# A change to a kernel

A Trainium2 kernel in Tile for eight cores. Each change is traced through the code before it is run; then its result is given, and at the end why.

## The inputs

From the reference program:

~~~python
D_MODEL = 2048
BATCH = 1
SEQ = 256
DEPTH = 1
HEAD_DIM = 128
N_HEADS = D_MODEL // HEAD_DIM
H_A = N_HEADS // 2
H_B = N_HEADS - H_A
D_A = H_A * HEAD_DIM
D_B = H_B * HEAD_DIM
D_PROJ = 3 * D_A + 3 * D_B + H_B
DILATED_PATTERNS = ((128, 1), (512, 4), (2048, 16))
NUM_BUCKETS = 32
MAX_DISTANCE = 2048
FOX_BLOCK = 128
D_FF = ((8 * D_MODEL // 3 + 127) // 128) * 128
RMS_EPS = 1e-6
NEG_INF = -1e30
ATTN_SCALE = HEAD_DIM ** -0.5
kernel_name = "hybrid_dilated_fox_macaron"
_drawn_inputs = setup_float32
def setup_float32(seed: int = 0) -> dict:
    key = jax.random.key(0)
    ks = jax.random.split(key, 17)
    f32 = jnp.float32
    def gain(k, shape):
        return (1.0 + 0.02 * jax.random.normal(k, shape)).astype(f32)
    x = jax.random.normal(ks[0], (BATCH, SEQ, D_MODEL), f32)
    ffn1_norm = gain(ks[1], (DEPTH, D_MODEL))
    ffn1_w_in = jax.random.normal(ks[2], (DEPTH, D_MODEL, 2 * D_FF), f32) * D_MODEL ** -0.5
    ffn1_w_out = jax.random.normal(ks[3], (DEPTH, D_FF, D_MODEL), f32) * D_FF ** -0.5
    mix_norm = gain(ks[4], (DEPTH, D_MODEL))
    w_in = jax.random.normal(ks[5], (DEPTH, D_MODEL, D_PROJ), f32) * D_MODEL ** -0.5
    q_norm_a = gain(ks[6], (DEPTH, HEAD_DIM))
    k_norm_a = gain(ks[7], (DEPTH, HEAD_DIM))
    q_norm_b = gain(ks[8], (DEPTH, HEAD_DIM))
    k_norm_b = gain(ks[9], (DEPTH, HEAD_DIM))
    forget_bias = (jnp.linspace(1.0, 4.0, H_B, dtype=f32)[None, :]
                   + 0.1 * jax.random.normal(ks[10], (DEPTH, H_B), f32))
    rel_bias_table = 0.5 * jax.random.normal(ks[11], (NUM_BUCKETS, H_A), f32)
    w_out = jax.random.normal(ks[12], (DEPTH, D_A + D_B, D_MODEL), f32) * (D_A + D_B) ** -0.5
    ffn2_norm = gain(ks[13], (DEPTH, D_MODEL))
    ffn2_w_in = jax.random.normal(ks[14], (DEPTH, D_MODEL, 2 * D_FF), f32) * D_MODEL ** -0.5
    ffn2_w_out = jax.random.normal(ks[15], (DEPTH, D_FF, D_MODEL), f32) * D_FF ** -0.5
    return {"x": x, "ffn1_norm": ffn1_norm, "ffn1_w_in": ffn1_w_in, "ffn1_w_out": ffn1_w_out,
            "mix_norm": mix_norm, "w_in": w_in, "q_norm_a": q_norm_a, "k_norm_a": k_norm_a,
            "q_norm_b": q_norm_b, "k_norm_b": k_norm_b, "forget_bias": forget_bias,
            "rel_bias_table": rel_bias_table, "w_out": w_out, "ffn2_norm": ffn2_norm,
            "ffn2_w_in": ffn2_w_in, "ffn2_w_out": ffn2_w_out}
def setup_float32(seed=0):
    import zlib
    import numpy as np
    out = dict(_drawn_inputs(seed))
    spreads = {}
    factors = {'ffn1_norm': 6.069,
     'mix_norm': 6.224,
     'q_norm_a': 8.0,
     'k_norm_a': 8.0,
     'q_norm_b': 8.0,
     'k_norm_b': 8.0,
     'ffn2_norm': 7.337}
    for name, (base, spread) in spreads.items():
        noise = np.random.default_rng([zlib.crc32(name.encode()), seed]).standard_normal(out[name].shape)
        drawn = base * np.exp(spread * noise) if base else spread * noise
        out[name] = __import__('jax').numpy.asarray(drawn.astype(out[name].dtype))
    for name, factor in factors.items():
        out[name] = (out[name] * factor).astype(out[name].dtype)
    return out
def setup_inputs():
    return {k: jnp.asarray(v).astype(jnp.bfloat16) for k, v in setup_float32(0).items()}
~~~

## The kernel

This version passes the check below. Lines that stand in the diff are not repeated here, as marked.

~~~python
import math
import numpy as np
import concourse.bass as bass
from concourse import mybir
BF = mybir.dt.bfloat16
FH = mybir.dt.float16
F32 = mybir.dt.float32
ACT = mybir.ActivationFunctionType
ALU = mybir.AluOpType
AX = mybir.AxisListType
D = 2048
FF = 5504
FS = FF // 8
EPS = 1e-6
NEG = -1e30
SCALE = 128 ** -0.5
GROUPS = [list(range(8))]
def input_shard_spec():
    return {}
def _bucket_table():
    d = np.arange(256)
    x = np.log(np.maximum(d.astype(np.float32), np.float32(1.0)) / np.float32(16)) / np.float32(math.log(128.0))
# ... lines 23 to 32 stand in the diff
    dist = 255 - u
    ok = (dist >= 0) & (dist < 256)
    dd = np.clip(dist, 0, 255)
    cnt = (dd <= 128).astype(np.int64) + (dd % 4 == 0) + (dd % 16 == 0)
    live = ok & (cnt > 0)
    t[0, :, 0:384] = np.where(live, np.log(np.maximum(cnt, 1)), NEG)[None]
    t[1, :, 0:384] = np.where(ok, 0.0, NEG)[None]
    for b in range(32):
        t[0, b, 384:768] = live & (bucket[dd] == b)
    t[1, :, 768:772] = 1.0
    return c, t
def kernel(tc, ins, outs):
    nc = tc.nc
    out = outs[0]
    cdat, tdat = _consts()
    cst_d = nc.inline_tensor(cdat, name="cst")
    typ_d = nc.inline_tensor(tdat, name="typ")
    skew_d = nc.dram_tensor("skew", (2, 128 * 384 + 512), F32, kind="Internal")
    ET = mybir.EngineType
    with tc.sbuf_pool(name="wpool", bufs=1) as wp, tc.sbuf_pool(name="work", bufs=1) as wk, \
            tc.psum_pool(name="ps", bufs=8) as pp, \
            tc.manual_schedule(engines={ET.PE, ET.Activation, ET.DVE, ET.Pool, ET.SP}):
        nc.scalar.preload_act_table_set("silu_and_others")
        pid = nc.sync.partition_id()
        typ = pid // 4
        hp = pid % 4
# ... lines 59 to 94 stand in the diff
                    for gu in range(2):
# ... lines 96 to 173 stand in the diff
            inc = cc.remote_dma_broadcast_einops(dst[:], src[:], remote_sem=s, **kw)
            cc.wait_inc(s, inc, acquire=[dst[:]])
        def norm_send(cc, xns, g, dst):
            n = len(xns)
            ss = wk.tile([128, n], F32, name="ss", tag=f"ss{n}", bufs=2)
            for i, xn in enumerate(xns):
                sq = wk.tile([128, 256], F32, name="sq", tag="sqrow")
                nc.scalar.activation(sq[:], xn, ACT.Square, accum_out=ss[:, i:i + 1])
            yield
# ... lines 183 to 190 stand in the diff
                nc.vector.scalar_tensor_tensor(hh[:], xn, rs[:, i:i + 1], g[:], ALU.mult, ALU.mult)
                hhs.append(hh)
            yield
            pt = psum(FH)
            for i, hh in enumerate(hhs):
                for fh in range(2):
                    nc.tensor.transpose(pt[:, (i * 2 + fh) * 128:(i * 2 + fh + 1) * 128],
                                        hh[:, fh * 128:(fh + 1) * 128], idh[:])
            sd = wk.tile([128, n * 256], FH, name="sd", tag=f"sd{n}")
            for i in range(n):
                nc.vector.tensor_copy(
                    sd[:, i * 256:(i + 1) * 256].rearrange("p (c h t) -> p h t c", c=8, h=2),
                    pt[:, i * 256:(i + 1) * 256].rearrange("p (h t c) -> p h t c", h=2, c=8))
            bcast(cc, dst, sd, repeat="R p f -> S p R f")
            yield
        def reduce(rcv, idn, xprev, dst):
            ps = psum()
            for r in range(8):
                nc.tensor.matmul(ps[:, 0:256], idn[:], rcv[:, r, :], start=(r == 0), stop=(r == 7))
            nc.vector.tensor_tensor(dst, ps[:, 0:256], xprev, ALU.add)
        def chain(cc, rcv, idn, xprev, dst, g, ag):
            reduce(rcv, idn, xprev, dst)
            yield from norm_send(cc, [dst], g, ag)
        evn = [0]
        def evac(dst, src):
            evn[0] += 1
            if evn[0] % 2:
                nc.scalar.copy(dst, src)
            else:
                nc.vector.tensor_copy(dst, src)
        def swig(hid, j0, nj, ts, gate, up):
            nt = ts.stop - ts.start
            sg = wk.tile([128, nj, nt], F32, name="sg", tag="sg", bufs=2)
            nc.scalar.activation(sg[:], gate, ACT.Silu)
            nc.vector.tensor_tensor(hid[:, j0:j0 + nj, ts], sg[:], up, ALU.mult)
        def tail(hid, ts, ps_t):
            sg = wk.tile([48, 128], F32, name="sgt", tag="sgt")
            up = wk.tile([48, 128], F32, name="upt", tag="upt")
# ... lines 229 to 240 stand in the diff
                if i == len(cols) - 1:
                    if g < 2:
                        swig(hid, g * 2, 2, ts, b0[:, 0:256].rearrange("p (j t) -> p j t", j=2),
                             b0[:, 256:512].rearrange("p (j t) -> p j t", j=2))
                    else:
                        swig(hid, 4, 1, ts, b0[:, 0:128].unsqueeze(1), b0[:, 128:256].unsqueeze(1))
                        tail(hid, ts, b0[:, 256:384])
                yield
        def in_group_wide(w, g, rhs, hid):
            bs = [psum(), psum()]
            for k in range(16):
                for gu in range(2):
                    for a in range(2):
                        nc.tensor.matmul(bs[gu][:, a * 256:(a + 1) * 256],
                                         w[:, k, gu, g * 256 + a * 128:g * 256 + a * 128 + 128], rhs(k),
                                         start=(k == 0 and a == 0), stop=(k == 15), skip_group_check=True)
            swig(hid, g * 2, 2, slice(0, 256), bs[0][:].rearrange("p (j t) -> p j t", j=2),
                 bs[1][:].rearrange("p (j t) -> p j t", j=2))
        def partial(cc, lhs, w, nj, dst):
            snd = wk.tile([128, D], BF, name="snd", bufs=2)
            for n in range(4):
                ps = psum()
                for j in range(nj):
                    nc.tensor.matmul(ps[:], lhs(j), w[:, j, n * 512:(n + 1) * 512],
                                     start=(j == 0), stop=(j == nj - 1))
                evac(snd[:, n * 512:(n + 1) * 512], ps[:])
                if n == 3:
                    bcast(cc, dst, snd, rearrange="R (S t) (c f) -> S (t c) R f", sizes={"t": 16, "f": 256})
                yield
        def drain(g):
            for _ in g:
                pass
        def go(g, n=1):
            for _ in range(n):
                next(g, None)
        x1 = [wp.tile([128, 256], F32, name=f"x1{h}") for h in range(2)]
# ... lines 277 to 352 stand in the diff
                for i in range(2):
                    nc.vector.scalar_tensor_tensor(
                        qkT[h][:, 2 * i:2 * i + 2, :].rearrange("p a b -> p (a b)"),
# ... lines 356 to 374 stand in the diff
                for i in range(2):
# ... lines 376 to 385 stand in the diff
                nm = wk.tile([128, 2], F32, name="nm")
                nc.vector.tensor_reduce(nm[:], lg[:], AX.X, ALU.max, negate=True)
                pr = wk.tile([128, 2, nk], BF, name="pr", tag=f"pr{h}")
                den = wk.tile([128, 2], F32, name="den")
# ... lines 390 to 396 stand in the diff
                    nc.vector.tensor_scalar_mul(pn[:, i, :], pr[:, i, :], den[:, i:i + 1])
                yield
                pt2 = psum(BF)
                for i in range(2):
                    for kb in range(h + 1):
                        o = (i * (h + 1) + kb) * 128
                        nc.tensor.transpose(pt2[:, o:o + 128], pn[:, i, kb * 128:(kb + 1) * 128], idb[:])
                pT = wk.tile([128, 2 * nk], BF, name="pT", tag=f"pT{h}")
                nc.vector.tensor_copy(pT[:], pt2[:, 0:2 * nk])
                yield
                po = psum()
                for i in range(2):
                    for kb in range(h + 1):
                        o = (i * (h + 1) + kb) * 128
                        nc.tensor.matmul(po[:, i * 128:(i + 1) * 128], vv[kb][:, i, :], pT[:, o:o + 128],
                                         start=(kb == 0), stop=(kb == h))
                mx = wk.tile([128, 2, 128], BF, name="mx")
                nc.scalar.copy(mx[:].rearrange("p a b -> p (a b)"), po[:, 0:256])
                yield
# ... lines 416 to 453 stand in the diff
            rc2 = [wp.tile([128, 8, 256], BF, name=f"rc2{h}", tag=f"rc0{h}") for h in range(2)]
# ... lines 455 to 478 stand in the diff
                bcast(cc, fin[h], res, repeat="R p f -> S p R f")
# ... lines 480 to 487 stand in the diff
~~~

## The check

Each version is built for the chip and then run in the instruction-level simulator with its race detector on. The run must end, and the outputs must be finite and agree with the reference within bounds. A version can fail by a data race, a semaphore race, a deadlock, NaN or inf, wrong values, a read of memory that it has not written, or a refusal by the build. The simulator fills memory that was never written with NaN and refuses most reads of bytes that still belong to an earlier tile. Tile gives a tile its slot at its first write; tiles of one tag take their slots in the order in which the code first writes them, while other ready work may be reordered; a deadlock over slots is found when the kernel is built. The race detector takes semaphore waits and drains, with what follows from them, as order. Queue order serves between TensorE's matmuls and transposes, except in the row-tile case below; on another engine it does not order a compute instruction's write after an earlier compute instruction's read, whatever the distance. It also counts as data races, when nothing orders them, two engines on one PSUM bank and 32-partition quadrant, reads included; two matmuls from different row tiles of one tiling mode into one bank and quadrant; and two Pool instructions in which different Q7 cores both read or both write the same 16 partitions, the cores being counted from each operand's start partition. A wait on an engine's compute instruction covers its earlier compute instructions. Most reads of SBUF or PSUM bytes last written under another tensor's name are refused, padding included.

## Change 1, to the kernel above

~~~diff
--- before.py
+++ after.py
@@ -23,10 +23,12 @@
     large = np.minimum(16 + (x * np.float32(16)).astype(np.int32), 31)
     return np.where(d < 16, d, large)
 def _consts():
-    c = np.zeros((128, 256), np.float32)
+    c = np.zeros((128, 512), np.float32)
     i = np.arange(128)
     c[:, 0:128] = np.eye(128)
     c[:, 128:256] = (i[:, None] // 8 == i[None, :] // 8) / D
+    c[:, 256:384] = i[:, None] <= i[None, :]
+    c[:, 384:512] = -1.0 * (i[:, None] > i[None, :])
     bucket = _bucket_table()
     t = np.zeros((2, 128, 772), np.float32)
     u = np.arange(384)
@@ -59,36 +61,41 @@
         def psum(dt=F32):
             return pp.tile([128, 512 if dt == F32 else 1024], dt, name="ps", tag="ps")
         flight = []
-        WINDOW = 4
+        WINDOW = [4]
         def wload(dst, src):
             i = nc.sync.dma_start(out=dst, in_=src)
-            if len(flight) >= WINDOW:
-                tc.add_manual_dep(i.ins, flight[-WINDOW].ins.name,
+            if len(flight) >= WINDOW[0]:
+                tc.add_manual_dep(i.ins, flight[-WINDOW[0]].ins.name,
                                   mybir.DependencyInfo(mybir.DependencyClass.Sync, mybir.DependencyReason.DATA),
                                   reason="bound the queue")
             flight.append(i)
         def sload(dst, src):
             nc.sync.dma_start(out=dst, in_=src)
-        xo = wp.tile([128, 2, 256], BF, name="xo")
+        gpid = nc.gpsimd.partition_id()
+        gtyp = gpid // 4
+        ghp = gpid % 4
         xs = ins["x"][0]
+        xf = wp.tile([128, 2, D], BF, name="xf", tag="xf")
         for h in range(2):
-            sload(xo[:, h, :], xs[bass.ds(pid * 16 + h * 128, 16), :].rearrange("t (c f) -> (t c) f", f=256))
-        cst = wp.tile([128, 256], F32, name="cst_s")
-        sload(cst[:], cst_d[:, :])
+            for c in range(2):
+                sload(xf[:, h, c * 1024:(c + 1) * 1024], xs[h * 128:(h + 1) * 128, c * 1024:(c + 1) * 1024])
+        cst = wp.tile([128, 512], F32, name="cst_s")
+        nc.scalar.dma_start(out=cst[:], in_=cst_d[:, :])
+        g1r = wp.tile([16, 128], BF, name="g1r")
+        nc.scalar.dma_start(out=g1r[:], in_=ins["ffn1_norm"][0].rearrange("(k p) -> k p", p=128))
         def own_gain(key):
             t = wp.tile([128, 256], BF, name="g_" + key)
             src = ins[key]
             sload(t[:], bass.AP(src.tensor if hasattr(src, "tensor") else src, 0, [[0, 16], [256, 8], [1, 256]]))
             return t
-        g1 = own_gain("ffn1_norm")
-        wt = wp.tile([128, 16, 2, 64], BF, name="wt1")
-        wt2 = wp.tile([128, 16, 2, 64], BF, name="wt2")
-        hid1 = wp.tile([128, 6, 256], BF, name="hid1")
-        hid2 = wp.tile([128, 6, 256], BF, name="hid2")
+        wt = wp.tile([128, 16, 2, 64], BF, name="wt")
+        hid = wp.tile([128, 6, 256], BF, name="hid")
+        w = wp.tile([128, 16, 2, 688], BF, name="w")
+        wo = wp.tile([128, 6, D], BF, name="wo")
         def zero_tail(eng, t):
             eng.memset(t[32:64, 5, :], 0.0)
             eng.memset(t[64:128, 5, :], 0.0)
-        def load_win(w, key):
+        def load_win(key):
             src = ins[key][0]
             for c0, cw in ((0, 256), (256, 256), (512, 176)):
                 for kc in range(4):
@@ -96,78 +103,55 @@
                         wload(w[:, kc * 4:kc * 4 + 4, gu, c0:c0 + cw],
                               src[kc * 512:kc * 512 + 512, bass.ds(pid * FS + gu * FF + c0, cw)]
                               .rearrange("(k p) f -> p k f", p=128))
-                        yield
-        def load_wout(w, key):
+        def load_wout(key):
             src = ins[key][0]
             for n in range(4):
                 cs = slice(n * 512, (n + 1) * 512)
                 for j in (0, 3):
                     nj = 3 if j == 0 else 2
-                    wload(w[:, j:j + nj, cs], src[bass.ds(pid * FS + j * 128, nj * 128), cs]
+                    wload(wo[:, j:j + nj, cs], src[bass.ds(pid * FS + j * 128, nj * 128), cs]
                           .rearrange("(j p) f -> p j f", p=128))
-                wload(w[0:48, 5, cs], src[bass.ds(pid * FS + 640, 48), cs])
-        w1 = wp.tile([128, 16, 2, 688], BF, name="w1", tag="win")
-        lw = load_win(w1, "ffn1_w_in")
-        for _ in range(8):
-            next(lw)
-        tys = wp.tile([128, 772], F32, name="tys")
-        rel = wp.tile([32, 2], BF, name="rel")
-        fb = wp.tile([128, 1], BF, name="fb")
-        gsel = wp.tile([128, 4], BF, name="gsel")
-        for _ in lw:
-            pass
-        wo1 = wp.tile([128, 6, D], BF, name="wo1", tag="wout")
-        zero_tail(nc.vector, wo1)
-        load_wout(wo1, "ffn1_w_out")
+                wload(wo[0:48, 5, cs], src[bass.ds(pid * FS + 640, 48), cs])
+        idb = wp.tile([128, 128], BF, name="idb")
+        idh = wp.tile([128, 128], FH, name="idh")
+        ihalf = wp.tile([128, 128], BF, name="ihalf")
+        epst = wp.tile([128, 1], F32, name="epst")
+        onet = wp.tile([128, 1], F32, name="onet")
+        onesb = wp.tile([128, 512], BF, name="onesb")
+        tri = wp.tile([128, 2, 128], FH, name="tri")
+        nc.vector.memset(onesb[:], 1.0)
+        nc.vector.memset(epst[:], EPS)
+        nc.vector.memset(onet[:], 1.0)
+        zero_tail(nc.vector, hid)
+        zero_tail(nc.vector, wo)
+        blk = cst[:, 128:256]
+        wu = psum()
+        for _ in range(9):
+            nc.tensor.matmul(wu[:], onesb[:, 0:128], onesb[:], start=True, stop=True)
+        load_win("ffn1_w_in")
+        load_wout("ffn1_w_out")
+        xo = wp.tile([128, 2, 256], BF, name="xo")
+        for h in range(2):
+            sload(xo[:, h, :], xs[bass.ds(pid * 16 + h * 128, 16), :].rearrange("t (c f) -> (t c) f", f=256))
         gm = own_gain("mix_norm")
-        wq = wp.tile([128, 16, 768], BF, name="wq")
-        wf2 = wp.tile([128, 16, 2], BF, name="wf2")
-        wf = wp.tile([128, 16, 2, 64], BF, name="wf")
+        wq = wp.tile([128, 16, 770], BF, name="wq")
         wsrc = ins["w_in"][0]
         for s in range(3):
             for kc in range(4):
                 wload(wq[:, kc * 4:kc * 4 + 4, s * 256:(s + 1) * 256],
                       wsrc[kc * 512:kc * 512 + 512, bass.ds(typ * 3072 + hp * 256 + s * 1024, 256)]
                       .rearrange("(k p) f -> p k f", p=128))
-            if s == 0:
-                sload(tys[:], typ_d[bass.ds(typ, 1), :, :].rearrange("a p f -> (a p) f"))
-                sload(rel[:], ins["rel_bias_table"][:, bass.ds(hp * 2, 2)])
-                for i in range(2):
-                    sload(fb[i * 64:(i + 1) * 64, :],
-                          ins["forget_bias"][:, bass.ds(hp * 2 + i, 1)].broadcast_to([64, 1]))
-                for i, key in enumerate(("q_norm_a", "k_norm_a", "q_norm_b", "k_norm_b")):
-                    sload(gsel[:, i:i + 1], ins[key][:, :].rearrange("a p -> p a"))
-                sload(wf2[:], wsrc[:, bass.ds(hp * 2 + 6144, 2)].rearrange("(k p) f -> p k f", p=128))
+        sload(wq[:, :, 768:770], wsrc[:, bass.ds(hp * 2 + 6144, 2)].rearrange("(k p) f -> p k f", p=128))
         wm = wp.tile([128, 2, D], BF, name="wm")
         for j in range(2):
             for n in range(2):
                 wload(wm[:, j, n * 1024:(n + 1) * 1024],
                       ins["w_out"][0][bass.ds(pid * 256 + j * 128, 128), n * 1024:(n + 1) * 1024])
         g2 = own_gain("ffn2_norm")
-        idb = wp.tile([128, 128], BF, name="idb")
-        idh = wp.tile([128, 128], FH, name="idh")
-        ihalf = wp.tile([128, 128], BF, name="ihalf")
-        ones = wp.tile([128, 128], F32, name="ones")
-        epst = wp.tile([128, 1], F32, name="epst")
-        onet = wp.tile([128, 1], F32, name="onet")
-        mhalf = wp.tile([128, 2], F32, name="mhalf")
-        onesb = wp.tile([128, 128], BF, name="onesb")
-        sel = wp.tile([128, 2, 128], F32, name="sel")
-        nc.gpsimd.memset(mhalf[:], -0.5)
-        for t in (wt, wt2):
-            nc.gpsimd.memset(t[:, :, :, 48:64], 0.0)
-        zero_tail(nc.gpsimd, hid1)
-        zero_tail(nc.gpsimd, hid2)
-        nc.vector.memset(epst[:], EPS)
-        nc.vector.memset(onet[:], 1.0)
-        nc.vector.memset(ones[:], 1.0)
-        nc.vector.memset(onesb[:], 1.0)
-        blk = cst[:, 128:256]
-        ag0 = wp.tile([128, 8, 512], FH, name="ag0")
         agm = [wp.tile([128, 8, 256], FH, name=f"agm{h}", tag=f"agm{h}") for h in range(2)]
         ag2 = [wp.tile([128, 8, 256], FH, name=f"ag2{h}") for h in range(2)]
         rc = [[wp.tile([128, 8, 256], BF, name=f"rc{s}{h}", tag=f"rc{s}{h}") for h in range(2)] for s in range(2)]
-        outs_a = [ag0, *rc[0], *agm, *rc[1], *ag2]
+        outs_a = [*rc[0], *agm, *rc[1], *ag2]
         sems = {}
         def bcast(cc, dst, src, **kw):
             s = sems[id(dst)]
@@ -183,8 +167,8 @@
             pm = psum()
             nc.tensor.matmul(pm[:, 0:n], blk, ss[:], start=True, stop=True)
             rs = wk.tile([128, n], F32, name="rs", tag=f"rs{n}", bufs=2)
-            nc.vector.tensor_scalar(rs[:], pm[:, 0:n], EPS, None, ALU.add)
-            nc.gpsimd.tensor_tensor(rs[:], rs[:], mhalf[:, 0:n], ALU.pow)
+            nc.vector.tensor_copy(rs[:], pm[:, 0:n])
+            nc.gpsimd.tensor_scalar(rs[:], rs[:], EPS, -0.5, ALU.add, ALU.pow)
             hhs = []
             for i, xn in enumerate(xns):
                 hh = wk.tile([128, 256], FH, name="hh", bufs=2)
@@ -229,12 +213,12 @@
             nc.scalar.activation(sg[:], ps_t[0:48, :], ACT.Silu)
             nc.scalar.copy(up[:], ps_t[64:112, :])
             nc.vector.tensor_tensor(hid[0:48, 5, ts], sg[:], up[:], ALU.mult)
-        def in_group(w, wtt, g, rhs, hid, ts):
+        def in_group(g, rhs, ts):
             b0 = psum()
             if g < 2:
                 cols = [w[:, :, gu, g * 256 + a * 128:g * 256 + a * 128 + 128] for gu in range(2) for a in range(2)]
             else:
-                cols = [w[:, :, 0, 512:640], w[:, :, 1, 512:640], wtt[:].rearrange("p k a b -> p k (a b)")]
+                cols = [w[:, :, 0, 512:640], w[:, :, 1, 512:640], wt[:].rearrange("p k a b -> p k (a b)")]
             for i, wv in enumerate(cols):
                 for k in range(16):
                     nc.tensor.matmul(b0[:, i * 128:(i + 1) * 128], wv[:, k], rhs(k), start=(k == 0), stop=(k == 15))
@@ -277,76 +261,125 @@
         x2 = [wp.tile([128, 256], F32, name=f"x2{h}") for h in range(2)]
         with tc.collective(replica_groups=GROUPS, shared_outs=[t[:] for t in outs_a], sems=len(outs_a)) as cc:
             sems.update({id(t): s for t, s in zip(outs_a, cc.sems)})
+            nc.vector.tensor_copy(idb[:], cst[:, 0:128])
             nc.vector.tensor_copy(idh[:], cst[:, 0:128])
-            drain(norm_send(cc, [xo[:, 0, :], xo[:, 1, :]], g1, ag0))
-            nc.vector.tensor_copy(idb[:], cst[:, 0:128])
+            hT = wp.tile([128, 16, 256], FH, name="hT")
+            gT = wp.tile([128, 16], F32, name="gT")
+            ptg = psum(BF)
+            nc.tensor.transpose(ptg[:, 0:16], g1r[:], idb[0:16, 0:16])
+            nc.scalar.copy(gT[:], ptg[:, 0:16])
+            dgs = []
+            for h in range(2):
+                s2 = wk.tile([128, 2], F32, name="s2", bufs=2)
+                j0 = wk.tile([128, 1024], F32, name="j0", tag="snd", bufs=2)
+                j1 = wk.tile([128, 1024], F32, name="j1", tag="snd", bufs=2)
+                nc.scalar.activation(j0[:], xf[:, h, 0:1024], ACT.Square, accum_out=s2[:, 0:1])
+                nc.vector.tensor_tensor_reduce(j1[:], xf[:, h, 1024:2048], xf[:, h, 1024:2048], 1.0, 0.0,
+                                               ALU.mult, ALU.add, s2[:, 1:2])
+                rs = wk.tile([128, 1], F32, name="rsx", bufs=2)
+                nc.vector.tensor_scalar(rs[:], s2[:, 0:1], s2[:, 1:2], 1.0 / D, ALU.add, ALU.mult)
+                nc.gpsimd.tensor_scalar(rs[:], rs[:], EPS, -0.5, ALU.add, ALU.pow)
+                dg = wk.tile([128, 128], FH, name="dg", bufs=2)
+                dgs.append((rs, dg))
+            for h in range(2):
+                rs, dg = dgs[h]
+                nc.vector.tensor_scalar(dg[:], cst[:, 0:128], rs[:], None, ALU.mult)
+                for kk in range(4):
+                    px = psum()
+                    for k in range(4):
+                        kf = kk * 4 + k
+                        nc.tensor.matmul(px[:, k * 128:(k + 1) * 128], xf[:, h, kf * 128:(kf + 1) * 128], dg[:],
+                                         start=True, stop=True)
+                    dst = hT[:, kk * 4:kk * 4 + 4, h * 128:(h + 1) * 128]
+                    if kk % 2 == 0:
+                        nc.vector.tensor_tensor(dst, px[:].rearrange("p (k t) -> p k t", k=4),
+                                                gT[:, kk * 4:kk * 4 + 4].unsqueeze(2).to_broadcast([128, 4, 128]),
+                                                ALU.mult)
+                    else:
+                        for k in range(4):
+                            nc.scalar.activation(dst[:, k, :], px[:, k * 128:(k + 1) * 128], ACT.Copy,
+                                                 scale=gT[:, kk * 4 + k:kk * 4 + k + 1])
+            tys = wp.tile([128, 772], F32, name="tys")
+            rel = wp.tile([32, 2], BF, name="rel")
+            fb = wp.tile([128, 2], BF, name="fb")
+            gsel = wp.tile([128, 4], BF, name="gsel")
+            nc.gpsimd.dma_start(out=tys[:], in_=typ_d[bass.ds(gtyp, 1), :, :].rearrange("a p f -> (a p) f"))
+            nc.gpsimd.dma_start(out=rel[:], in_=ins["rel_bias_table"][:, bass.ds(ghp * 2, 2)])
+            nc.gpsimd.dma_start(out=fb[:], in_=ins["forget_bias"][:, bass.ds(ghp * 2, 2)].broadcast_to([128, 2]))
+            for i, key in enumerate(("q_norm_a", "k_norm_a", "q_norm_b", "k_norm_b")):
+                nc.gpsimd.dma_start(out=gsel[:, i:i + 1], in_=ins[key][:, :].rearrange("a p -> p a"))
+            nc.gpsimd.memset(wt[:, :, :, 48:64], 0.0)
+            in_group_wide(w, 0, lambda k: hT[:, k, :], hid)
+            for gu in range(2):
+                nc.gpsimd.tensor_copy(wt[:, :, gu, 0:48], w[:, :, gu, 640:688])
             nc.vector.tensor_scalar_mul(ihalf[:], cst[:, 0:128], 0.5)
+            nc.vector.tensor_copy(tri[:].rearrange("p a b -> p (a b)"), cst[:, 256:512])
+            flag = tys[:, 768:769]
+            oh = wp.tile([32, 384], BF, name="oh")
+            nc.vector.tensor_copy(oh[:], tys[0:32, 384:768])
+            bias = wp.tile([128, 2, 256], F32, name="bias")
             for i in range(2):
-                nc.vector.tensor_copy(sel[:, i, :], cst[:, i * 64:i * 64 + 1].to_broadcast([128, 128]))
-            a0 = ag0[:].rearrange("p r (h k t) -> p h r k t", h=2, k=16)
-            in_group_wide(w1, 0, lambda k: a0[:, :, :, k, :], hid1)
-            for gu in range(2):
-                nc.gpsimd.tensor_copy(wt[:, :, gu, 0:48], w1[:, :, gu, 640:688])
-            in_group_wide(w1, 1, lambda k: a0[:, :, :, k, :], hid1)
+                pb = psum()
+                nc.tensor.matmul(pb[:, 0:384], rel[:, i:i + 1].to_broadcast([32, 128]), oh[:], start=True, stop=True)
+                row = wk.tile([128, 384], F32, name="row", tag="sqrow", bufs=2)
+                nc.vector.tensor_tensor(row[:], pb[:, 0:384], tys[:, 0:384], ALU.add)
+                nc.gpsimd.dma_start(out=skew_d[i:i + 1, 0:128 * 384].rearrange("a (p f) -> (a p) f", p=128), in_=row[:])
+            for i in range(2):
+                nc.gpsimd.dma_start(
+                    out=bias[:, i, :],
+                    in_=skew_d[i:i + 1, 127:127 + 128 * 383].rearrange("a (p f) -> (a p) f", p=128)[:, 0:256])
+            gq = wp.tile([128, 2], F32, name="gq")
+            nc.vector.tensor_tensor(gq[:], gsel[:, 2:4], gsel[:, 0:2], ALU.subtract)
+            nc.vector.scalar_tensor_tensor(gq[:], gq[:], flag, gsel[:, 0:2], ALU.mult, ALU.add)
+            nc.vector.tensor_scalar_mul(gq[:, 0:1], gq[:, 0:1], SCALE)
+            in_group_wide(w, 1, lambda k: hT[:, k, :], hid)
             th = [slice(0, 128), slice(128, 256)]
-            drain(in_group(w1, wt, 2, lambda k: a0[:, 0, :, k, :], hid1, th[0]))
-            drain(partial(cc, lambda j: hid1[:, j, th[0]], wo1, 6, rc[0][0]))
-            drain(in_group(w1, wt, 2, lambda k: a0[:, 1, :, k, :], hid1, th[1]))
+            drain(in_group(2, lambda k: hT[:, k, th[0]], th[0]))
+            drain(partial(cc, lambda j: hid[:, j, th[0]], wo, 6, rc[0][0]))
+            WINDOW[0] = 3
+            load_win("ffn2_w_in")
+            g2B = in_group(2, lambda k: hT[:, k, th[1]], th[1])
+            outB = partial(cc, lambda j: hid[:, j, th[1]], wo, 6, rc[0][1])
+            chA = chain(cc, rc[0][0], ihalf, xo[:, 0, :], x1[0][:], gm, agm[0])
+            drain(g2B)
             nc.scalar.preload_act_table_set("natural_log_exp_and_others")
-            w2 = wp.tile([128, 16, 2, 688], BF, name="w2", tag="win")
-            drain(load_win(w2, "ffn2_w_in"))
-            outB = partial(cc, lambda j: hid1[:, j, th[1]], wo1, 6, rc[0][1])
-            chA = chain(cc, rc[0][0], ihalf, xo[:, 0, :], x1[0][:], gm, agm[0])
-            go(outB)
             go(chA)
             go(outB)
             go(chA)
             go(outB)
             go(chA)
-            go(outB)
-            wo2 = wp.tile([128, 6, D], BF, name="wo2", tag="wout")
-            zero_tail(nc.gpsimd, wo2)
-            load_wout(wo2, "ffn2_w_out")
-            for i in range(2):
-                nc.gpsimd.tensor_copy(wf[:, :, i, :], wf2[:, :, i:i + 1].to_broadcast([128, 16, 64]))
-            oh = wp.tile([32, 384], BF, name="oh")
-            nc.gpsimd.tensor_copy(oh[:], tys[0:32, 384:768])
-            bias = wp.tile([128, 2, 256], F32, name="bias")
-            for i in range(2):
-                pb = psum()
-                nc.tensor.matmul(pb[:, 0:384], rel[:, i:i + 1].to_broadcast([32, 128]), oh[:], start=True, stop=True)
-                row = wk.tile([128, 384], F32, name="row", tag="sqrow")
-                nc.vector.tensor_tensor(row[:], pb[:, 0:384], tys[:, 0:384], ALU.add)
-                nc.scalar.dma_start(out=skew_d[i:i + 1, 0:128 * 384].rearrange("a (p f) -> (a p) f", p=128), in_=row[:])
-                nc.scalar.dma_start(
-                    out=bias[:, i, :],
-                    in_=skew_d[i:i + 1, 127:127 + 128 * 383].rearrange("a (p f) -> (a p) f", p=128)[:, 0:256])
-            flag = tys[:, 768:769]
-            gq = wp.tile([128, 2], F32, name="gq")
-            nc.vector.tensor_tensor(gq[:], gsel[:, 2:4], gsel[:, 0:2], ALU.subtract)
-            nc.vector.scalar_tensor_tensor(gq[:], gq[:], flag, gsel[:, 0:2], ALU.mult, ALU.add)
-            nc.vector.tensor_scalar_mul(gq[:, 0:1], gq[:, 0:1], SCALE)
+            drain(outB)
+            load_wout("ffn2_w_out")
             qkT = [wp.tile([128, 4, 128], FH, name=f"qkT{h}") for h in range(2)]
             vv = [wp.tile([128, 2, 128], BF, name=f"vv{h}") for h in range(2)]
-            ncs = wp.tile([128, 256], F32, name="ncs")
+            nl = [wp.tile([128, 2, 2], FH, name=f"nl{h}") for h in range(2)]
+            amc = wp.tile([128, 2, 16, 128], FH, name="amc", tag="xf")
             pqv = {}
             def qkv(h):
                 am = agm[h][:].rearrange("p r (k t) -> p r k t", k=16)
+                for q in range(2):
+                    nc.gpsimd.tensor_copy(
+                        amc[:, h, q * 8:q * 8 + 8, :].rearrange("p k (r t) -> p k r t", r=8),
+                        am[:, :, q * 8:q * 8 + 8, :].rearrange("p r k t -> p k r t"))
                 pq, pv = psum(), psum()
                 pqv[h] = (pq, pv)
-                for i in range(7):
-                    o = pq[:, i * 128:(i + 1) * 128] if i < 4 else pv[:, (i - 4) * 128:(i - 3) * 128]
+                for i in range(4):
                     for k in range(16):
-                        wl = wq[:, k, i * 128:(i + 1) * 128] if i < 6 else wf[:, k].rearrange("p a b -> p (a b)")
-                        nc.tensor.matmul(o, wl, am[:, :, k, :], start=(k == 0), stop=(k == 15))
+                        nc.tensor.matmul(pq[:, i * 128:(i + 1) * 128], wq[:, k, i * 128:(i + 1) * 128],
+                                         am[:, :, k, :], start=(k == 0), stop=(k == 15))
                     yield
+                for k in range(16):
+                    nc.tensor.matmul(pv[:, 0:258], amc[:, h, k, :], wq[:, k, 512:770], start=(k == 0), stop=(k == 15))
+                    if k == 7:
+                        yield
+                yield
             def attn(cc, h, dst):
                 pq, pv = pqv[h]
                 sq = wk.tile([128, 512], BF, name="sqq")
                 nc.scalar.activation(sq[:], pq[:], ACT.Square)
                 yield
                 pss = psum()
-                nc.tensor.matmul(pss[:], onesb[:], sq[:], start=True, stop=True)
+                nc.tensor.matmul(pss[:], onesb[:, 0:128], sq[:], start=True, stop=True)
                 r4 = wk.tile([128, 512], F32, name="r4")
                 nc.scalar.activation(r4[:], pss[:], ACT.Ln, bias=epst[:], scale=1.0 / 128)
                 nc.scalar.activation(r4[:], r4[:], ACT.Exp, scale=-0.5)
@@ -356,19 +389,18 @@
                         pq[:, i * 256:(i + 1) * 256], gq[:, i:i + 1], r4[:, i * 256:(i + 1) * 256],
                         ALU.mult, ALU.mult)
                 yield
-                z = wk.tile([128, 128], F32, name="z")
-                e = wk.tile([128, 128], F32, name="e")
-                nc.vector.tensor_scalar(z[:], pv[:, 256:384], fb[:], None, ALU.add)
+                z = wk.tile([128, 2], F32, name="z")
+                e = wk.tile([128, 2], F32, name="e")
+                nc.vector.tensor_tensor(z[:], pv[:, 256:258], fb[:], ALU.add)
                 nc.scalar.activation(e[:], z[:], ACT.Abs)
                 nc.scalar.activation(e[:], e[:], ACT.Exp, scale=-1.0)
                 nc.scalar.activation(e[:], e[:], ACT.Ln, bias=onet[:])
                 nc.vector.tensor_scalar(z[:], z[:], -1.0, 0.0, ALU.mult, ALU.max)
                 nc.vector.tensor_tensor(z[:], z[:], e[:], ALU.add)
                 nc.vector.tensor_scalar(z[:], z[:], flag, None, ALU.mult)
-                nc.vector.tensor_tensor_scan(ncs[:, h * 128:(h + 1) * 128], ones[:], z[:],
-                                             0.0 if h == 0 else ncs[:, 127:128], ALU.mult, ALU.add)
-                vt = wk.tile([128, 256], BF, name="vt")
-                nc.scalar.copy(vt[:], pv[:, 0:256])
+                nc.vector.tensor_copy(nl[h][:, 0, :], z[:])
+                nc.vector.tensor_tensor(nl[h][:, 1, :], z[:], nl[h][:, 0, :], ALU.subtract)
+                nc.scalar.copy(vv[h][:].rearrange("p a b -> p (a b)"), pv[:, 0:256])
                 yield
                 nk = 128 * (h + 1)
                 pl = psum()
@@ -376,10 +408,9 @@
                     for kb in range(h + 1):
                         o = pl[:, i * nk + kb * 128:i * nk + kb * 128 + 128]
                         nc.tensor.matmul(o, qkT[h][:, i, :], qkT[kb][:, 2 + i, :], start=True, stop=False)
-                        nc.tensor.matmul(o, sel[:, i, :], ncs[:, kb * 128:(kb + 1) * 128], start=False, stop=True)
-                ptv = psum(BF)
-                for i in range(2):
-                    nc.tensor.transpose(ptv[:, i * 128:(i + 1) * 128], vt[:, i * 128:(i + 1) * 128], idb[:])
+                        for a in range(2):
+                            nc.tensor.matmul(o, nl[kb][:, a, i:i + 1].to_broadcast([128, 128]),
+                                             tri[:, h - kb, :], start=False, stop=(a == 1))
                 lg = wk.tile([128, 2, nk], F32, name="lg", tag=f"lg{h}")
                 nc.vector.tensor_tensor(lg[:], pl[:, 0:2 * nk].rearrange("p (a b) -> p a b", a=2),
                                         bias[:, :, 256 - nk:256], ALU.add)
@@ -390,7 +421,6 @@
                 for i in range(2):
                     nc.scalar.activation(pr[:, i, :], lg[:, i, :], ACT.Exp, bias=nm[:, i:i + 1],
                                          accum_out=den[:, i:i + 1])
-                nc.scalar.copy(vv[h][:].rearrange("p a b -> p (a b)"), ptv[:, 0:256])
                 nc.vector.reciprocal(den[:], den[:])
                 pn = wk.tile([128, 2, nk], BF, name="pn", tag=f"pn{h}")
                 for i in range(2):
@@ -416,38 +446,37 @@
                 yield from partial(cc, lambda j: mx[:, j, :], wm, 2, dst)
             qA = qkv(0)
             chB = chain(cc, rc[0][1], ihalf, xo[:, 1, :], x1[1][:], gm, agm[1])
-            go(qA, 4)
             atA = attn(cc, 0, rc[1][0])
-            go(atA)
+            go(qA, 3)
             go(chB)
             go(qA)
             go(atA)
-            go(chB)
             go(qA)
             go(chB)
+            go(atA)
             go(qA)
             go(atA)
+            go(chB)
             qB = qkv(1)
+            atB = attn(cc, 1, rc[1][1])
             go(atA)
-            go(qB, 2)
+            go(qB, 1)
             go(atA)
             go(qB)
             go(atA)
             go(qB)
-            atB = attn(cc, 1, rc[1][1])
-            go(atB)
             drain(atA)
             go(qB)
             go(atB)
-            go(qB, 2)
+            go(qB)
             go(atB)
+            go(qB)
             go(atB)
             ch2A = chain(cc, rc[1][0], idb, x1[0][:], x2[0][:], g2, ag2[0])
             ch2B = chain(cc, rc[1][1], idb, x1[1][:], x2[1][:], g2, ag2[1])
             go(ch2A)
             go(atB)
             go(ch2A)
-            go(atB)
             drain(ch2A)
             drain(atB)
             nc.scalar.preload_act_table_set("silu_and_others")
@@ -455,24 +484,22 @@
             fin = [wp.tile([128, 8, 256], BF, name=f"fin{h}", tag=f"agm{h}") for h in range(2)]
             outs_b = [*rc2, *fin]
             a2 = [ag2[h][:].rearrange("p r (k t) -> p r k t", k=16) for h in range(2)]
-            g0 = in_group(w2, wt2, 0, lambda k: a2[0][:, :, k, :], hid2, th[0])
-            go(g0, 4)
+            for gu in range(2):
+                nc.vector.tensor_copy(wt[:, :, gu, 0:48], w[:, :, gu, 640:688])
+            def in2(h):
+                for g in range(3):
+                    yield from in_group(g, lambda k: a2[h][:, :, k, :], th[h])
+            iA = in2(0)
+            go(iA, 3)
             go(ch2B)
-            for gu in range(2):
-                nc.vector.tensor_copy(wt2[:, :, gu, 0:48], w2[:, :, gu, 640:688])
-            g1_ = in_group(w2, wt2, 1, lambda k: a2[0][:, :, k, :], hid2, th[0])
-            go(g1_)
+            go(iA, 2)
             go(ch2B)
-            go(g1_)
+            go(iA, 2)
             drain(ch2B)
-            drain(g1_)
+            drain(iA)
         with tc.collective(replica_groups=GROUPS, shared_outs=[t[:] for t in outs_b], sems=4) as cc:
             sems.update({id(t): s for t, s in zip(outs_b, cc.sems)})
-            drain(in_group(w2, wt2, 2, lambda k: a2[0][:, :, k, :], hid2, th[0]))
-            for g in range(2):
-                drain(in_group(w2, wt2, g, lambda k: a2[1][:, :, k, :], hid2, th[1]))
-            drain(partial(cc, lambda j: hid2[:, j, th[0]], wo2, 6, rc2[0]))
-            drain(in_group(w2, wt2, 2, lambda k: a2[1][:, :, k, :], hid2, th[1]))
+            drain(partial(cc, lambda j: hid[:, j, th[0]], wo, 6, rc2[0]))
             def finish(h):
                 res = wk.tile([128, 256], BF, name="res")
                 reduce(rc2[h], ihalf, x2[h][:], res[:])
@@ -480,8 +507,9 @@
                 nc.sync.dma_start(
                     out=out[0, h * 128:(h + 1) * 128, :].rearrange("(r t) (c f) -> (t c) r f", r=8, f=256),
                     in_=fin[h][:])
-            oB = partial(cc, lambda j: hid2[:, j, th[1]], wo2, 6, rc2[1])
-            go(oB, 2)
+            iB = in2(1)
+            go(iB, 5)
             finish(0)
-            drain(oB)
+            drain(iB)
+            drain(partial(cc, lambda j: hid[:, j, th[1]], wo, 6, rc2[1]))
             finish(1)
~~~

### Trace

**1. The diff by hunk.**
- `_consts`: `c` widens to 512 columns: inclusive mask at 256:384, negative strict mask at 384:512.
- Setup: `WINDOW` becomes a list. `xf` (all tokens) replaces the gathered first norm. One `w`, `wo`, `hid`, `wt` replace the pairs `w1/w2`, `wo1/wo2`, `hid1/hid2`, `wt/wt2`. `load_win` and `load_wout` lose `yield` or the tile argument.
- `wq` gains two forget columns; `ag0`, `sel`, `ones`, `mhalf`, `wf`, `wf2` go; `outs_a` has 8 tiles.
- `norm_send`: the epsilon add moves to Pool.
- `in_group`: reads the outer `w`, `wt`, `hid`.
- Main body: `hT` is built locally; small loads move to Pool; the FFN1 and FFN2-load order changes; `qkv` uses `amc` (tag `xf`).
- `attn`: `z` is token-major, `nl` and `tri` replace the scan, and `vv` is copied directly.
- Tail: go counts change, and the FFN2 order changes.

**2. Space.** Does the new set still fit? Pool `wp` in bytes: `xf`/`amc` 8192, `cst` 2048, `g1r` 256, `wt` 4096, `hid` 3072, `w` 44032, `wo` 24576, identities 768, `onesb` 1024, `tri` 512, `xo` 1024, gains 1024, `wq` 24640, `wm` 8192, `agm` 8192, `ag2` 8192, `rc` 16384, `hT` 8192, `tys` 3104, `oh` 768, `bias` 2048, `qkT` 2048, `vv` 1024, `x1`/`x2` 4096, small ones about 320. That is near 177.8 thousand. `wk` adds about 30.6 thousand (`snd` 8192, `sg` 4096, `row` 3072, the rest small). The total is about 208,400 of about 212,800. The old set, added the same way, is about 212,350, so the footprint shrinks.

**3. First norm.** `dg` is the identity scaled by `rs`. Each `px` matmul gives `xf[t, f] * rs[t]` with feature on the partition. `ptg[:, 0:16]` is the transpose of `g1r`, so `gT[p, k]` is gain `k*128+p`. Column `h*128+t` of `hT` is the natural token. The earlier layout was column (h, r, t), with core r holding tokens `h*128 + r*16 + t`, which is the same order. `rs` is `(s2[0]+s2[1])/D`, then `(+EPS)^-0.5` on Pool, all in SBUF. Four `start=True` matmuls at disjoint columns of one bank do no accumulation, so a cleared bit costs nothing. The values hold.

**4. Forget bias.** `z` is now [token, 2]. For `kb == h`, `tri[:, 0, :]` gives the sum over p <= c of `z[p]`. For h=1, kb=0, `tri[:, 1, :]` gives minus the sum over p > c, which is the old running sum less block 0's total. Block 1 lacks that same total, so each row shifts by a constant that softmax removes. `nl[:, 0]` plus `nl[:, 1]` keeps `z` to two fp16 parts. Consistent.

**5. qkv.** Yields are four, then one at k=7, then one at the end: six. The `qA` calls are 3, 1, 1, 1. The first `atA` (reads `pq`) follows the fourth; the third `atA` (reads `pv[:, 256:258]`) follows the sixth. `qB`: 1, 1, 1, 1, then 1, 1 between the `atB` steps, the same order. `amc` takes `xf`'s slot at its first write, after `xf`'s last matmul in code order. `pv[:, 0:258]` is token-major, so the copy to `vv` needs no transpose.

**6. Reused weight buffers.** The passing code put FFN2's input weights in `w2`, a second tile of tag `win`, allocated after `drain(in_group(w1, wt, 2, ..., th[1]))`. Now there is only `w`. Does any FFN1 read of `w` come after FFN2's load? The lines, in order:

`drain(in_group(2, lambda k: hT[:, k, th[0]], th[0]))`
`drain(partial(cc, lambda j: hid[:, j, th[0]], wo, 6, rc[0][0]))`
`load_win("ffn2_w_in")`
`g2B = in_group(2, lambda k: hT[:, k, th[1]], th[1])`
`drain(g2B)`

**7. Is `load_win` lazy?** Its `yield` is removed, so the call runs the whole loop at once: chunks (0,256), (256,256), (512,176), four `kc`, two `gu`, 24 DMAs. The last chunk writes `w[:, kc*4:kc*4+4, gu, 512:688]` from `ffn2_w_in`. `in_group` is a generator, so its matmuls are issued only by `drain(g2B)`, after all 24 writes.

**8. What `g2B` reads.** With `g == 2`, `cols = [w[:, :, 0, 512:640], w[:, :, 1, 512:640], wt...]`. First trip: i=0, k=0 reads `w[:, 0, 0, 512:640]`. Middle: i=1, k=8 reads `w[:, 8, 1, 512:640]`. Both hold FFN2 weights by then. Last: i=2, k=15 reads `wt`, still FFN1's columns 640:688, since `wt` is refilled only before `in2(0)`. Tile records the read after the write on the same tile, so the matmuls wait for the new load. There is no race and no unwritten byte: same tensor, finite data, wrong matrix. Could an older copy survive elsewhere? No line copies columns 512:640.

**9. Extent.** `swig(hid, 4, 1, ts, ...)` puts the wrong 128 hidden features of 688 into `hid[:, 4, 128:256]` on every core. `outB` multiplies them by `wo`, still `ffn1_w_out` because `load_wout("ffn2_w_out")` follows `drain(outB)`. About 19 percent of FFN1's hidden units are wrong for tokens 128 to 255. With `ffn1_norm` scaled by 6.069, the halved FFN1 term is not small next to `x`. The error reaches `x1[1]`, the attention of the second half, and the output.

**10. Remaining places.** `zero_tail` on `hid` and `wo` runs once; later writes touch only partitions 0:48 of block 5, so 48:128 stay zero. `wt[..., 48:64]` is zeroed once and never rewritten. `load_wout` comes after `outB`. In the second FFN, `in2(0)` fills `th[0]` before its `partial`, and `in2(1)` fills `th[1]` before its own. `row` asks `bufs=2` on tag `sqrow` where `sq` gives none; the Trainium skill does not say how that is taken, and no printed line makes it an error. `fin` reuses `agm`; the new Pool reads of `agm` precede it, and a peer's `fin` send needs this core's `rc2` parts. Pool touches no PSUM in the added code.

**11. Weighing.** One fault is certain on every schedule: `drain(g2B)` reads columns 512:640 of `w` after `load_win("ffn2_w_in")` has replaced them. Dependency tracking enforces that order, so the run should end with finite output that disagrees with the reference. A build refusal over the `sqrow` buffer counts is a small residual possibility.

Verdict before the run: it gives wrong values (chance of passing: 3 in 100).

### Result

The version was refused by the build.

~~~text
AssertionError: tensor_scalar on nc.gpsimd: op0=add and op1=pow must each be one of bypass, add, subtract, mult, max, min, is_equal, is_gt, is_ge, is_le, is_lt, the Pool engine's TENSOR_SCALAR op set (neuron-cc: NCC_IXCG966 "Instruction engine check failed (Pool)"; a bit-vector op pair is a Vector-engine-only form there, NCC_IBIR766). not_equal and the bit-vector ops run on nc.vector.tensor_scalar; divide, pow, mod and abs_max on neither engine's tensor_scalar
~~~

## Trying a fix

The build refuses the Pool `tensor_scalar` with `op0=add` and `op1=pow`: `pow` is outside the set the message lists, and it is on neither engine's `tensor_scalar`. The change wrote that line twice, for `rs` in `norm_send` and in the new first norm, and dropped `mhalf`. The passing kernel raised to -0.5 by a Pool `tensor_tensor` against `mhalf`. A repair can bring back that exponent tile and that form at both places, with `EPS` added before it on the Vector engine. Behind the refusal stands the fault of steps 6 to 9: the 24 loads of `load_win("ffn2_w_in")` precede `drain(g2B)` in program order, so columns 512:640 of `w` are FFN2's. The load belongs after that drain.

~~~diff
--- before.py
+++ after.py
@@ -120,4 +120,6 @@
         onesb = wp.tile([128, 512], BF, name="onesb")
         tri = wp.tile([128, 2, 128], FH, name="tri")
+        mhalf = wp.tile([128, 2], F32, name="mhalf")
+        nc.gpsimd.memset(mhalf[:], -0.5)
         nc.vector.memset(onesb[:], 1.0)
         nc.vector.memset(epst[:], EPS)
@@ -168,6 +170,6 @@
             nc.tensor.matmul(pm[:, 0:n], blk, ss[:], start=True, stop=True)
             rs = wk.tile([128, n], F32, name="rs", tag=f"rs{n}", bufs=2)
-            nc.vector.tensor_copy(rs[:], pm[:, 0:n])
-            nc.gpsimd.tensor_scalar(rs[:], rs[:], EPS, -0.5, ALU.add, ALU.pow)
+            nc.vector.tensor_scalar(rs[:], pm[:, 0:n], EPS, None, ALU.add)
+            nc.gpsimd.tensor_tensor(rs[:], rs[:], mhalf[:, 0:n], ALU.pow)
             hhs = []
             for i, xn in enumerate(xns):
@@ -279,5 +281,6 @@
                 rs = wk.tile([128, 1], F32, name="rsx", bufs=2)
                 nc.vector.tensor_scalar(rs[:], s2[:, 0:1], s2[:, 1:2], 1.0 / D, ALU.add, ALU.mult)
-                nc.gpsimd.tensor_scalar(rs[:], rs[:], EPS, -0.5, ALU.add, ALU.pow)
+                nc.vector.tensor_scalar(rs[:], rs[:], EPS, None, ALU.add)
+                nc.gpsimd.tensor_tensor(rs[:], rs[:], mhalf[:, 0:1], ALU.pow)
                 dg = wk.tile([128, 128], FH, name="dg", bufs=2)
                 dgs.append((rs, dg))
@@ -338,9 +341,9 @@
             drain(partial(cc, lambda j: hid[:, j, th[0]], wo, 6, rc[0][0]))
             WINDOW[0] = 3
-            load_win("ffn2_w_in")
             g2B = in_group(2, lambda k: hT[:, k, th[1]], th[1])
             outB = partial(cc, lambda j: hid[:, j, th[1]], wo, 6, rc[0][1])
             chA = chain(cc, rc[0][0], ihalf, xo[:, 0, :], x1[0][:], gm, agm[0])
             drain(g2B)
+            load_win("ffn2_w_in")
             nc.scalar.preload_act_table_set("natural_log_exp_and_others")
             go(chA)
~~~

Both powers return to the form that the passing kernel built, and every FFN1 read of `w` now precedes its reload in program order. The tile `mhalf` holds 8 bytes per partition, far below the roughly 4,500 that step 2 leaves. The refusal came before the bias rows, `qkv` and the tail were built, so the unequal `bufs` of tag `sqrow`, the new `amc` copies or a race there may still show. Chance of passing: 66 in 100.

The patched version was refused by the build.

~~~text
AssertionError: In a pool, same tags must have the same bufs, align_bytes and offset, but bufs 1 != 2 or align_bytes 32 != 32 or offset None != None for sqrow
~~~

### A second try, on top of the first

The first try cured its fault: the build no longer objects to `pow`. Another fault that the refusal hid now shows, the one step 10 left open. The message asks one `bufs` of all tiles of a tag in a pool and names 1 and 2 for `sqrow`. In `wk`, whose default is `bufs=1`, `norm_send` makes `sq` with that tag and no count, while the change gave `row` the same tag with `bufs=2`. The other two pairs in the message, 32 and None, are equal. Both sites need one count. Giving `sq` two buffers keeps the change's aim for the two bias rows, and step 2 already counted 3072 bytes for the tag. The other shared tag with a count, `snd`, states `bufs=2` at `j0`, `j1` and `snd` alike.

~~~diff
--- before.py
+++ after.py
@@ -164,5 +164,5 @@
             ss = wk.tile([128, n], F32, name="ss", tag=f"ss{n}", bufs=2)
             for i, xn in enumerate(xns):
-                sq = wk.tile([128, 256], F32, name="sq", tag="sqrow")
+                sq = wk.tile([128, 256], F32, name="sq", tag="sqrow", bufs=2)
                 nc.scalar.activation(sq[:], xn, ACT.Square, accum_out=ss[:, i:i + 1])
             yield
~~~

Both `sqrow` sites now agree, and each slot is sized by `row`, 384 fp32 values or 1536 bytes, so two take the 3072 that the total of about 208,400 includes. A second slot only loosens the wait between successive `sq` tiles. The rest of the schedule, the Pool copies into `amc` and the simulator's race check have still not been reached, and they carry the remaining risk. Chance of passing: 72 in 100.

The patched version passed the check.

The run confirms that the build takes equal counts on `sqrow` and the Pool `tensor_tensor` power, and that the whole patched version passes; it was not run on a chip. The patch cures the faults. It gives up the joined add and power on Pool, and the start of FFN2's loads ahead of `g2B`. No run tested the move of `load_win` alone, so the wrong values rest on the trace. The first try added `EPS` on the Vector engine; that is not needed, since the message lists `add` for Pool's `tensor_scalar`, and only the power had to leave that form.

## Why change 1 failed

An instruction's operators are checked against the set of that instruction on its engine, and the rule comes from the first message: `pow` is in the set of neither engine's `tensor_scalar`. Before the change the add stood on Vector and the power was a two-tensor instruction, whose set includes it.

The second fault's rule comes from the second message: tiles that share a tag in a pool must have the same `bufs`, `align_bytes` and `offset`, and here `bufs` differed. Both sites had taken the pool's default until the change gave one of them a count of its own.

On a chip. The build refuses this version, so no program exists and nothing reaches a chip.

The trace in hindsight. Step 3 went wrong at "`(+EPS)^-0.5` on Pool, all in SBUF". It checked the memory of the operands and the values, and took the operator pair as legal for Pool's `tensor_scalar`; "all in SBUF" itself is right. Step 10 visited Pool only for its reads of `agm` and for PSUM, not for its operators. The removed line with `mhalf` and `ALU.pow` as a `tensor_tensor` was printed beside its replacement, and a whole tile kept only to hold −0.5 hints that the scalar form was unavailable. The exact operator set appears only in the message.

Step 10 saw the unequal `bufs` on tag `sqrow` and let it pass because no printed line made it an error. The build does refuse it, as the run after the first try shows. Step 11 kept it as a small residual possibility, where it was certain once the build came that far.

Steps 6 to 9 name a further fault, the reload of `w` before `drain(g2B)`. The code supports it, and the patched version moves the load after that drain, but its effect was never run. Ranked first, it yielded to two refusals at build time. Step 11's "the run should end with finite output" is therefore false: no run began, and the `sqrow` counts were the only build risk that it weighed.

To carry over. When a change moves an operator to another instruction or engine, check it against the set of that instruction on that engine: `pow` accepted in a Pool `tensor_tensor` does not make it legal in `tensor_scalar`, on Pool or on Vector. When it gives a tile a `bufs`, `align_bytes` or `offset` of its own, every tile of that tag in the pool needs the same.
